# A change to a kernel

A Trainium2 kernel in Tile for eight cores. Each change is traced through the code before it is run; then its result is given, and at the end why.

## The inputs

From the reference program:

~~~python
D_MODEL = 1024
BATCH = 1
SEQ = 1024
DEPTH = 1
GRID_W = 64
CTX_LEN = 256
N_DIR = 2
N_BRANCH = 2
EPS = 1e-6
LRU_WIDTH = 1024
LRU_HEADS = 16
LRU_HEAD_DIM = LRU_WIDTH // LRU_HEADS
LRU_CONV = 4
LRU_C = 8.0
SSD_INNER = 2 * D_MODEL
SSD_HEAD_DIM = 64
SSD_HEADS = SSD_INNER // SSD_HEAD_DIM
SSD_GROUPS = 4
SSD_STATE = 128
SSD_CONV = 4
SSD_CHUNK = 128
SSD_CONV_DIM = SSD_INNER + 2 * SSD_GROUPS * SSD_STATE
FFN_DIM = 2816
FFN_CONV = 3
IN_SIZES = (LRU_WIDTH, LRU_WIDTH, SSD_INNER, SSD_CONV_DIM, N_DIR * SSD_HEADS, N_BRANCH * D_MODEL)
IN_DIM = 2 * LRU_WIDTH + SSD_INNER + SSD_CONV_DIM + N_DIR * SSD_HEADS + N_BRANCH * D_MODEL
kernel_name = "hybrid_rglru_ssd_convffn_dit"
~~~

The reference program's inputs, by name, type and shape, before any split over the cores:

~~~text
x: bfloat16 [1, 1024, 1024]
c: bfloat16 [1, 1024]
ctx: bfloat16 [1, 256, 1024]
c_ctx: bfloat16 [1024]
ada_w: bfloat16 [1, 1024, 6144]
ada_b: bfloat16 [1, 6144]
norm_mix_w: bfloat16 [1, 1024]
norm_ffn_w: bfloat16 [1, 1024]
w_in: bfloat16 [1, 1024, 9280]
lru_conv_w: bfloat16 [1, 4, 1024]
lru_conv_b: bfloat16 [1, 1024]
lru_wa: bfloat16 [1, 2, 16, 64, 64]
lru_ba: bfloat16 [1, 2, 1024]
lru_wx: bfloat16 [1, 2, 16, 64, 64]
lru_bx: bfloat16 [1, 2, 1024]
lru_lambda: bfloat16 [1, 2, 1024]
lru_proj: bfloat16 [1, 1024, 1024]
ssd_conv_w: bfloat16 [1, 4, 3072]
ssd_conv_b: bfloat16 [1, 3072]
ssd_dt_bias: bfloat16 [1, 2, 32]
ssd_a_log: bfloat16 [1, 2, 32]
ssd_d: bfloat16 [1, 32]
ssd_norm_w: bfloat16 [1, 2048]
ssd_proj: bfloat16 [1, 2048, 1024]
w_out: bfloat16 [1, 1024, 1024]
ffn_w_up: bfloat16 [1, 1024, 5632]
ffn_conv_w: bfloat16 [1, 3, 3, 2816]
ffn_conv_b: bfloat16 [1, 2816]
ffn_w_down: bfloat16 [1, 2816, 1024]
final_norm_w: bfloat16 [1024]
~~~

## The kernel

This version passes the check below.

~~~python
import concourse.bass as bass
from concourse import mybir
F32 = mybir.dt.float32
BF = mybir.dt.bfloat16
AF = mybir.ActivationFunctionType
OP = mybir.AluOpType
EPS = 1e-6
ALL = ("core_a", "core_b", "hbm")
GROUPS = [list(range(8))]
def input_shard_spec():
    return {
        "ada_w": (None, None, ALL),
        "ada_b": (None, ALL),
        "lru_conv_w": (None, None, ALL),
        "lru_conv_b": (None, ALL),
        "lru_wa": (None, None, ALL, None, None),
        "lru_ba": (None, None, ALL),
        "lru_wx": (None, None, ALL, None, None),
        "lru_bx": (None, None, ALL),
        "lru_lambda": (None, None, ALL),
        "ssd_dt_bias": (None, None, ALL),
        "ssd_a_log": (None, None, ALL),
        "ssd_d": (None, ALL),
        "ffn_conv_w": (None, None, None, ALL),
        "ffn_conv_b": (None, ALL),
    }
def kernel(tc, ins, outs):
    nc = tc.nc
    V, S, G, T, D = nc.vector, nc.scalar, nc.gpsimd, nc.tensor, nc.sync
    out = outs[0]
    pid = D.partition_id()
    const = tc.alloc_tile_pool(name="const", bufs=1)
    psp = tc.alloc_tile_pool(name="ps", bufs=8, space=bass.MemoryType.PSUM)
    def bank(shape, dt=F32, nm="bank"):
        return psp.tile(shape, dt, name=nm, tag="bank")
    def ct(shape, dt, nm, pool=None):
        return (pool or const).tile(shape, dt, name=nm, tag=nm)
    def memset(eng, ap, v):
        eng.memset(ap, v)
    w_ssdproj = const.tile([128, 16, 1024], BF, name="w_ssdproj", tag="w32")
    xown = ct([128, 1024], BF, "xown")
    fw_row = ct([128, 1024], BF, "fw_row")
    hpool = tc.alloc_tile_pool(name="hpool", bufs=1, side="right")
    hT = ct([128, 8, 1280], BF, "hT", hpool)
    NW = 1288
    W = ct([128, 8, NW], BF, "W", hpool)
    front = tc.alloc_tile_pool(name="front", bufs=1)
    ada = ct([128, 8, 768], BF, "ada", front)
    pa = ct([32, 128], BF, "pa")
    V.memset(pa[:], 0.0)
    D.dma_start(out=pa[0:8, :], in_=ins["c"][0, :].rearrange("(k p) -> k p", p=128))
    S.dma_start(out=pa[8:16, :], in_=ins["c_ctx"][:].rearrange("(k p) -> k p", p=128))
    D.dma_start(out=pa[16:22, :], in_=ins["ada_b"][0, :].rearrange("(k p) -> k p", p=128))
    S.dma_start(out=pa[22:30, :], in_=ins["norm_mix_w"][0, :].rearrange("(k p) -> k p", p=128))
    for kk in range(0, 8, 4):
        D.dma_start(out=ada[:, kk:kk + 4, :], in_=ins["ada_w"][0, kk * 128:(kk + 4) * 128, :].rearrange("(k p) c -> p k c", p=128))
    xst = []
    for i in range(5):
        xt = front.tile([128, 2, 1024], BF, name="xst", tag="xst", bufs=5)
        src = ins["ctx"][0] if i == 0 else ins["x"][0, (i - 1) * 256:i * 256, :]
        S.dma_start(out=xt[:], in_=src.rearrange("(i p) c -> p i c", p=128))
        xst += [xt[:, 0, :], xt[:, 1, :]]
    ZX, ZB = 4096, 6144
    g4 = pid // 2
    CXS, CB, CC, CLX, CZ, CLG, CGT, CDT = 0, 256, 384, 512, 640, 896, 1024, 1280
    w_in = ins["w_in"]
    def ldw(c0, off, n):
        D.dma_start(out=W[:, :, c0:c0 + n], in_=w_in[0, :, bass.ds(off, n)].rearrange("(k p) c -> p k c", p=128))
    ident = ct([128, 128], BF, "ident")
    V.memset(ident[:], 0.0)
    G.affine_select(out=ident[:], in_=ident[:], compare_op=OP.not_equal, fill=1.0, base=0, pattern=[[-1, 128]], channel_multiplier=1)
    ones32 = ct([128, 128], F32, "ones32")
    V.memset(ones32[:], 1.0)
    U32 = ct([128, 128], F32, "U32")
    G.affine_select(out=U32[:], in_=ones32[:], compare_op=OP.is_ge, fill=0.0, base=0, pattern=[[1, 128]], channel_multiplier=-1)
    L32 = ct([128, 128], F32, "L32")
    G.affine_select(out=L32[:], in_=ones32[:], compare_op=OP.is_ge, fill=0.0, base=0, pattern=[[-1, 128]], channel_multiplier=1)
    NEG = -1e30
    mask = ct([128, 2, 4, 128], BF, "mask")
    V.memset(mask[:], 0.0)
    G.affine_select(out=mask[:, 0], in_=mask[:, 0], compare_op=OP.is_ge, fill=NEG, base=0, pattern=[[0, 4], [1, 128]], channel_multiplier=-1)
    G.affine_select(out=mask[:, 1], in_=mask[:, 1], compare_op=OP.is_ge, fill=NEG, base=0, pattern=[[0, 4], [-1, 128]], channel_multiplier=1)
    selm = ct([128, 2, 8], F32, "selm")
    V.memset(selm[:], 0.0)
    for q in range(2):
        for sp in range(3):
            G.affine_select(out=selm[:, q], in_=selm[:, q], compare_op=OP.not_equal, fill=1.0, base=-8 * sp - 32 * q, pattern=[[-1, 8]], channel_multiplier=1)
    onesr = ct([128, 128], BF, "onesr")
    V.memset(onesr[:], 0.0)
    V.memset(onesr[0:1, :], 1.0)
    onesc = ct([128, 1], BF, "onesc")
    V.memset(onesc[:], 1.0)
    nhalf = ct([128, 16], F32, "nhalf")
    V.memset(nhalf[:], -0.5)
    def rsqrt_mean(dst, ssq, n, tmp):
        G.tensor_scalar(tmp, ssq, 1.0 / n, EPS, OP.mult, OP.add)
        G.tensor_tensor(dst, tmp, nhalf[:, 0:ssq.shape[1]], OP.pow)
    ET = mybir.EngineType
    front_order = tc.manual_schedule(engines={ET.PE, ET.Activation, ET.DVE, ET.Pool})
    front_order.__enter__()
    ssq = ct([128, 10], F32, "ssq")
    rtmp = ct([128, 10], F32, "rtmp")
    rstd = ct([128, 10], F32, "rstd")
    paT = ct([128, 32], F32, "paT")
    scT = ct([128, 8, 2], BF, "scT")
    sth = ct([128, 16], F32, "sth")
    mods_mine = ct([128, 12], F32, "mods_mine")
    mods = ct([128, 8, 12], F32, "mods")
    m48 = mods[:].rearrange("p r (t s) -> p (r t) s", s=2)
    pa_ps = bank([128, 32], BF)
    T.transpose(pa_ps[:], pa[:], ident[0:32, 0:32])
    V.tensor_copy(paT[:], pa_ps[:])
    S.activation(sth[:], paT[:, 0:16], AF.Tanh, scale=0.5)
    V.tensor_scalar(sth[:], sth[:], 0.5, 0.5, OP.mult, OP.add)
    V.tensor_tensor(scT[:].rearrange("p k s -> p s k"), sth[:].rearrange("p (s k) -> p s k", s=2), paT[:, 0:16].rearrange("p (s k) -> p s k", s=2), OP.mult)
    def sumsq(i):
        junk = front.tile([128, 1024], BF, name="junkA", bufs=1)
        S.activation(junk[:], xst[i], AF.Square, accum_out=ssq[:, i:i + 1])
    xns, tps = {}, {}
    def xscale(i, eng=None):
        rsqrt_mean(rstd[:, i:i + 2], ssq[:, i:i + 2], 1024.0, rtmp[:, i:i + 2])
        for j in (i, i + 1):
            xns[j] = front.tile([128, 1024], BF, name="xn", bufs=4)
            if eng is G:
                G.tensor_scalar(xns[j][:], xst[j], rstd[:, j:j + 1], 1.0, OP.mult, OP.mult)
            else:
                V.tensor_scalar(xns[j][:], xst[j], rstd[:, j:j + 1], None, OP.mult)
    def xtrans(j):
        tps[j] = bank([128, 8, 128], BF)
        for k in range(8):
            T.transpose(tps[j][:, k, :], xns[j][:, k * 128:(k + 1) * 128], ident[:])
    def xevac(j):
        V.tensor_copy(hT[:, :, j * 128:(j + 1) * 128], tps[j][:])
    AB = ct([128, 4, 8], F32, "AB")
    def modx(half):
        sl = slice(256 + half * 512, 768 + half * 512)
        for k in range(8):
            V.tensor_scalar(hT[:, k, sl], hT[:, k, sl], AB[:, 0, k:k + 1], AB[:, 2, k:k + 1], OP.mult, OP.add)
    for i in range(4):
        sumsq(i)
    mod_ps = bank([128, 6, 2])
    for t in range(6):
        for k in range(8):
            T.matmul(mod_ps[:, t, :], ada[:, k, t * 128:(t + 1) * 128], scT[:, k, :], start=(k == 0), stop=(k == 7))
    V.tensor_tensor(mods_mine[:].rearrange("p (t s) -> p t s", s=2), mod_ps[:], paT[:, 16:22].unsqueeze(2).to_broadcast([128, 6, 2]), OP.add)
    with tc.collective(replica_groups=GROUPS, shared_outs=[mods[:]], sems=1) as cc:
        inc = cc.remote_dma_broadcast_einops(mods[:], mods_mine[:], remote_sem=cc.sems[0], repeat="R p f -> S p R f")
        G.memset(W[0:1, 0, CDT:CDT + 4], 0.0)
        for hold in (w_ssdproj[0:1, 0, 0:4], xown[0:1, 0:4], fw_row[0:1, 0:4]):
            G.memset(hold, 0.0)
        ldw(CDT, pid * 4 + 7168, 4)
        ldw(CDT + 4, pid * 4 + 7200, 4)
        ldw(CGT, pid * 128 + 7232, 128)
        ldw(CGT + 128, pid * 128 + 8256, 128)
        ldw(CLX, pid * 128, 128)
        ldw(CB, g4 * 128 + ZB, 128)
        ldw(CXS, pid * 256 + ZX, 256)
        ldw(CC, g4 * 128 + ZB + 512, 128)
        NPB = 96
        pb = ct([NPB, 128], BF, "pb")
        V.memset(pb[:], 0.0)
        rows = []
        def ldrow(src, n):
            r = len(rows)
            rows.extend([0] * n)
            D.dma_start(out=pb[r:r + n, 0:src.shape[-1]], in_=src)
            return r
        scw = ins["ssd_conv_w"]
        scb = ins["ssd_conv_b"]
        R_LCW = ldrow(ins["lru_conv_w"][0], 4)
        R_XCW = ldrow(scw[0, :, bass.ds(pid * 256, 128)], 4)
        ldrow(scw[0, :, bass.ds(pid * 256 + 128, 128)], 4)
        ldrow(scw[0, :, bass.ds(g4 * 128 + 2048, 128)], 4)
        ldrow(scw[0, :, bass.ds(g4 * 128 + 2560, 128)], 4)
        R_LCB = ldrow(ins["lru_conv_b"][0:1, :], 1)
        R_BCB = ldrow(scb[0:1, bass.ds(g4 * 128 + 2048, 128)], 1)
        R_CCB = ldrow(scb[0:1, bass.ds(g4 * 128 + 2560, 128)], 1)
        R_BA = ldrow(ins["lru_ba"][0], 2)
        R_BX = ldrow(ins["lru_bx"][0], 2)
        R_LAM = ldrow(ins["lru_lambda"][0], 2)
        R_SNW = ldrow(ins["ssd_norm_w"][0, :].rearrange("(k p) -> k p", p=128), 16)
        R_NFW = ldrow(ins["norm_ffn_w"][0, :].rearrange("(k p) -> k p", p=128), 8)
        fcw = ins["ffn_conv_w"][0].rearrange("a b c -> (a b) c")
        R_FCW = ldrow(fcw[:, 0:128], 9)
        ldrow(fcw[:, 128:256], 9)
        ldrow(fcw[:, 256:352], 9)
        R_FCB = ldrow(ins["ffn_conv_b"][0:1, 0:128], 1)
        ldrow(ins["ffn_conv_b"][0:1, 128:256], 1)
        ldrow(ins["ffn_conv_b"][0:1, 256:352], 1)
        assert len(rows) <= NPB
        dtb = ct([128, 8], BF, "dtb")
        alog = ct([128, 8], BF, "alog")
        D.dma_start(out=dtb[:], in_=ins["ssd_dt_bias"][0].rearrange("a b -> (a b)").partition_broadcast(128))
        D.dma_start(out=alog[:], in_=ins["ssd_a_log"][0].rearrange("a b -> (a b)").partition_broadcast(128))
        dsk = ct([128, 4], BF, "dsk")
        D.dma_start(out=dsk[:], in_=ins["ssd_d"][0].partition_broadcast(128))
        brow = ct([128, 384], BF, "brow")
        V.memset(brow[:], 0.0)
        D.dma_start(out=brow[0:1, 0:256], in_=scb[0:1, bass.ds(pid * 256, 256)])
        D.dma_start(out=brow[0:1, 256:384], in_=scb[0:1, bass.ds(g4 * 128 + 2048, 128)])
        wg = ct([128, 2, 2, 128], BF, "wg")
        V.memset(wg[:], 0.0)
        for gi, nm in enumerate(("lru_wa", "lru_wx")):
            for h in range(2):
                D.dma_start(out=wg[h * 64:(h + 1) * 64, :, gi, h * 64:(h + 1) * 64], in_=ins[nm][0, :, h].rearrange("d i j -> i d j"))
        ldw(CZ, pid * 256 + 2048, 256)
        ldw(CLG, pid * 128 + 1024, 128)
        D.dma_start(out=w_ssdproj[:], in_=ins["ssd_proj"][0].rearrange("(k p) c -> p k c", p=128))
        D.dma_start(out=xown[:], in_=ins["x"][0, bass.ds(pid * 128, 128), :])
        D.dma_start(out=fw_row[:], in_=ins["final_norm_w"][:].partition_broadcast(128))
        xscale(0)
        xtrans(0)
        xtrans(1)
        for i in range(2, 6, 2):
            xscale(i)
            xevac(i - 2)
            xevac(i - 1)
            xtrans(i)
            xtrans(i + 1)
            sumsq(i + 2)
            sumsq(i + 3)
        xevac(4)
        xevac(5)
        xscale(6)
        cc.wait_inc(cc.sems[0], inc, acquire=[mods[:]])
    for s in range(2):
        V.scalar_tensor_tensor(AB[:, s, :], m48[:, 8:16, s], 1.0, paT[:, 22:30], OP.add, OP.mult)
        V.tensor_copy(AB[:, 2 + s, :], m48[:, 0:8, s])
    xtrans(6)
    xtrans(7)
    sumsq(8)
    sumsq(9)
    xscale(8, G)
    modx(0)
    xevac(6)
    S.copy(hT[:, :, 7 * 128:8 * 128], tps[7][:])
    xtrans(8)
    xtrans(9)
    xevac(8)
    xevac(9)
    modx(1)
    for k in range(8):
        S.activation(hT[:, k, 0:256], hT[:, k, 0:256], AF.Identity, scale=AB[:, 1, k:k + 1], bias=AB[:, 3, k:k + 1])
    nega = ct([128, 8], F32, "nega")
    front_order.__exit__(None, None, None)
    grow = ct([128, 2, 1024], BF, "grow")
    AB2 = ct([128, 2, 8], F32, "AB2")
    gtA = ct([128, 8, 256], BF, "gtA")
    ylA = ct([128, 8, 128], BF, "ylA")
    gA = ct([128, 8, 2, 128], BF, "gA")
    def a2a(dst, src, pattern):
        with tc.collective(replica_groups=GROUPS, shared_outs=[dst], sems=1) as cc:
            inc = cc.remote_dma_broadcast_einops(dst, src, remote_sem=cc.sems[0], rearrange=pattern)
            cc.wait_inc(cc.sems[0], inc, acquire=[dst])
    front.release()
    mix = tc.alloc_tile_pool(name="mix", bufs=1, reuse_waits="tile")
    wk = tc.alloc_tile_pool(name="wk", bufs=2, reuse_waits="tile")
    pe_order = tc.manual_schedule(engines={ET.PE, ET.Activation})
    pe_order.__enter__()
    sm = lambda nm, dt=F32, n=80: ct([128, n], dt, nm, mix)
    v4 = lambda t: t[:].rearrange("p (d i h) -> p d i h", d=2, i=10)
    gt = ct([128, 8, 256], BF, "gt", mix)
    xr = sm("xr")
    dtb2 = dtb[:].rearrange("p (d h) -> p d h", d=2)
    def gt_tile(i):
        ps = bank([128, 264])
        for k in range(8):
            T.matmul(ps[:], hT[:, k, i * 128:(i + 1) * 128], W[:, k, CGT:CGT + 264], start=(k == 0), stop=(k == 7))
        gf = wk.tile([128, 256], F32, name="gf", tag="e0")
        S.activation(gf[:], ps[:, 0:256], AF.Tanh, scale=0.5)
        V.tensor_scalar(gt[:, i - 2, :], gf[:], 0.5, 0.5, OP.mult, OP.add)
        V.tensor_tensor(v4(xr)[:, :, i, :], ps[:, 256:264].rearrange("p (d h) -> p d h", d=2), dtb2, OP.add)
    for i in range(2, 10):
        gt_tile(i)
    dt_ps = bank([128, 2, 8])
    for i in range(2):
        for k in range(8):
            T.matmul(dt_ps[:, i, :], hT[:, k, i * 128:(i + 1) * 128], W[:, k, CDT:CDT + 8], start=(k == 0), stop=(k == 7))
        V.tensor_tensor(v4(xr)[:, :, i, :], dt_ps[:, i, :].rearrange("p (d h) -> p d h", d=2), dtb2, OP.add)
    a2a(gtA[:], gt[:], "R p S f -> S p R f")
    pb_ps = bank([128, NPB], BF)
    T.transpose(pb_ps[:], pb[:], ident[0:NPB, 0:NPB])
    pbT = ct([128, NPB], F32, "pbT")
    V.tensor_copy(pbT[:], pb_ps[:])
    for q, base in ((0, 16), (1, 40)):
        gb_ = wk.tile([128, 8, 128], BF, name="gbc")
        G.tensor_copy(gb_[:], m48[:, base:base + 8, 0].unsqueeze(2).to_broadcast([128, 8, 128]))
        for half in range(2):
            ps = bank([128, 512])
            for k in range(4):
                T.matmul(ps[:, k * 128:(k + 1) * 128], gb_[:, half * 4 + k, :], ident[:], start=True, stop=True)
            S.copy(grow[:, q, half * 512:(half + 1) * 512], ps[:])
    SEG = [(0, 256, 2), (256, 512, 262), (768, 512, 774)]
    xp = ct([128, 5, 1288], BF, "xp", mix)
    for c0 in (0, 258):
        G.memset(xp[:, :, c0:c0 + (2 if c0 == 0 else 4)], 0.0)
    G.memset(xp[:, :, 1286:1288], 0.0)
    def proj1(col, si, seg, fn):
        t0, n, dst = seg
        ps = bank([128, 512])
        for k in range(8):
            T.matmul(ps[:, 0:n], W[:, k, col:col + 128], hT[:, k, t0:t0 + n], start=(k == 0), stop=(k == 7))
        fn(si, ps, n, dst)
    def proj(m, col, on, segs=None):
        for si, seg in enumerate(segs or SEG):
            proj1(col, si, seg, lambda si, ps, n, dst: on(xp[:, m, dst:dst + n], ps[:, 0:n]))
    glg = ct([128, 1024], BF, "glg", mix)
    def lgproj(half):
        proj1(CLG, half, SEG[1 + half], lambda si, ps, n, dst: S.activation(glg[:, si * 512:(si + 1) * 512], ps[:], AF.Gelu_apprx_tanh))
    proj(4, CLX, V.tensor_copy)
    ax, el, dtt, da = sm("ax"), sm("el"), sm("dtt"), sm("da")
    S.activation(nega[:], alog[:], AF.Exp)
    S.activation(ax[:], xr[:], AF.Abs)
    S.activation(el[:], ax[:], AF.Exp, scale=-1.0)
    lsa = ct([128, 2], F32, "lsa")
    lsb = ct([128, 2], F32, "lsb")
    c4 = ct([128, 2], F32, "c4")
    S.activation(lsa[:], pbT[:, R_LAM:R_LAM + 2], AF.Abs)
    S.activation(lsa[:], lsa[:], AF.Exp, scale=-1.0)
    S.activation(el[:], el[:], AF.Ln, bias=1.0)
    S.activation(lsa[:], lsa[:], AF.Ln, bias=1.0)
    V.scalar_tensor_tensor(dtt[:], xr[:], 0.0, el[:], OP.max, OP.add)
    for d in range(2):
        V.scalar_tensor_tensor(v4(da)[:, d], v4(dtt)[:, d], -1.0, nega[:, d * 4:(d + 1) * 4].unsqueeze(1).to_broadcast([128, 10, 4]), OP.mult, OP.mult)
    ldt = sm("ldt")
    V.tensor_scalar(ldt[:], dtt[:], 1e-18, None, OP.max)
    S.activation(ldt[:], ldt[:], AF.Ln)
    NDG = 20
    diag = ct([128, NDG, 128], BF, "diag", mix)
    for i in range(NDG):
        V.tensor_scalar(diag[:, i, :], ident[:], pbT[:, R_LCW + i:R_LCW + i + 1], None, OP.mult)
    V.tensor_scalar(lsb[:], pbT[:, R_LAM:R_LAM + 2], 0.0, 4.0, OP.min, OP.mult)
    V.scalar_tensor_tensor(c4[:], lsa[:], -4.0, lsb[:], OP.mult, OP.add)
    hb = ct([128, 4], F32, "hb")
    V.tensor_scalar(hb[:], pbT[:, R_BA:R_BA + 4], 0.5, None, OP.mult)
    V.scalar_tensor_tensor(AB2[:, 0, :], m48[:, 32:40, 0], 1.0, pbT[:, R_NFW:R_NFW + 8], OP.add, OP.mult)
    V.tensor_copy(AB2[:, 1, :], m48[:, 24:32, 0])
    for half in range(2):
        lgproj(half)
    u = ct([128, 1280], BF, "u", mix)
    for t0, n, dst in SEG:
        ps = bank([128, 512])
        for j in range(4):
            T.matmul(ps[:, 0:n], diag[:, j, :], xp[:, 4, dst + j - 2:dst + j - 2 + n], start=(j == 0), stop=(j == 3))
        V.tensor_scalar(u[:, t0:t0 + n], ps[:, 0:n], pbT[:, R_LCB:R_LCB + 1], None, OP.add)
    proj(2, CB, V.tensor_copy, SEG[0:1])
    hh = ct([128, 2, 1280], BF, "hh", mix)
    avs, ths, tis = [], [], []
    for d in range(2):
        tr = mix.tile([128, 1280], F32, name="tr")
        ti = mix.tile([128, 1280], BF, name="ti%d" % d)
        for t0, n, dst in SEG:
            ps = bank([128, 512])
            T.matmul(ps[:, 0:n], wg[:, d, 0, :], u[:, t0:t0 + n], start=True, stop=True)
            S.activation(tr[:, t0:t0 + n], ps[:, 0:n], AF.Tanh, scale=0.5, bias=hb[:, d:d + 1])
            ps = bank([128, 512])
            T.matmul(ps[:, 0:n], wg[:, d, 1, :], u[:, t0:t0 + n], start=True, stop=True)
            S.activation(ti[:, t0:t0 + n], ps[:, 0:n], AF.Tanh, scale=0.5, bias=hb[:, 2 + d:3 + d])
        av = ct([128, 1280], F32, "av%d" % d, mix)
        th = ct([128, 1280], BF, "th%d" % d, mix)
        S.activation(av[:], tr[:], AF.Exp, scale=c4[:, d:d + 1], bias=c4[:, d:d + 1])
        S.activation(th[:], tr[:], AF.Tanh, scale=c4[:, d:d + 1], bias=c4[:, d:d + 1])
        sq = mix.tile([128, 1280], BF, name="sq")
        (G if d == 0 else V).tensor_tensor(sq[:], av[:], av[:], OP.mult)
        V.scalar_tensor_tensor(th[:], sq[:], 1.0, th[:], OP.add, OP.mult)
        V.tensor_scalar(th[:], th[:], -0.25, 0.0, OP.mult, OP.max)
        V.scalar_tensor_tensor(ti[:], ti[:], 1.0, u[:], OP.add, OP.mult)
        avs.append(av)
        ths.append(th)
        tis.append(ti)
        if d == 0:
            proj(2, CB, V.tensor_copy, SEG[1:])
            proj(0, CXS, V.tensor_copy, SEG[0:1])
            cs_ps = bank([128, 160])
            T.matmul(cs_ps[:, 0:40], U32[:], da[:, 0:40], start=True, stop=True)
            T.matmul(cs_ps[:, 40:80], L32[:], da[:, 40:80], start=True, stop=True)
            T.matmul(cs_ps[:, 80:160], ones32[:], da[:], start=True, stop=True)
            cs, tot, wst, etot, lmc = sm("cs"), sm("tot"), sm("wst"), sm("etot"), sm("lmc")
            V.tensor_copy(cs[:], cs_ps[:, 0:80])
            S.activation(etot[:], cs_ps[:, 80:160], AF.Exp)
            V.tensor_tensor(tot[:], cs_ps[:, 80:160], cs[:], OP.subtract)
            S.activation(wst[:], tot[:], AF.Exp)
            V.tensor_tensor(wst[:], wst[:], dtt[:], OP.mult)
            V.tensor_tensor(lmc[:], ldt[:], cs[:], OP.subtract)
            ecs = sm("ecs")
            S.activation(ecs[:], cs_ps[:, 0:80], AF.Exp)
            spl = ct([128, 8, 24], BF, "spl", mix)
            spm = ct([128, 8, 56], BF, "spm", mix)
            G.memset(spm[:], 0.0)
            G.memset(spm[:, :, 0:24], 1.0)
            for q, src in enumerate((cs, lmc)):
                rv = src[:].rearrange("p (d i h) -> p d i h", d=2, i=10)[:, :, 2:10, :]
                for sp in range(3):
                    sv = (spl[:, :, sp * 8:(sp + 1) * 8] if q == 0 else spm[:, :, 32 + sp * 8:40 + sp * 8]).rearrange("p c (d h) -> p d c h", d=2)
                    for dd in range(2):
                        V.tensor_copy(sv[:, dd], rv[:, dd])
                        if sp < 2:
                            V.tensor_tensor(rv[:, dd], rv[:, dd], sv[:, dd], OP.subtract)
            csT = ct([128, 1024], BF, "csT", mix)
            lmT = ct([128, 1024], BF, "lmT", mix)
            G.memset(csT[:], 0.0)
            G.memset(lmT[:], 0.0)
    proj(0, CXS, V.tensor_copy, SEG[1:])
    proj(1, CXS + 128, V.tensor_copy)
    for d in range(2):
        av, ti, iu = avs[d], tis[d], ths[d]
        bq = mix.tile([128, 1280], BF, name="bq", tag="sq")
        S.activation(bq[:], ths[d][:], AF.Sqrt)
        V.tensor_tensor(iu[:], ti[:], bq[:], OP.mult)
        if d == 0:
            V.tensor_tensor_scan(hh[:, 0, :], av[:], iu[:], 0.0, OP.mult, OP.add)
        else:
            V.tensor_tensor_scan(hh[:, 1, 0:256][:, ::-1], av[:, 0:256][:, ::-1], iu[:, 0:256][:, ::-1], 0.0, OP.mult, OP.add)
            V.tensor_tensor_scan(hh[:, 1, 256:1280][:, ::-1], av[:, 256:1280][:, ::-1], iu[:, 256:1280][:, ::-1], hh[:, 1, 0:1], OP.mult, OP.add)
    for n, src, dst in ((24, spl, csT), (56, spm, lmT)):
        tq = bank([n, 1024], BF)
        for c in range(8):
            T.transpose(tq[:, c * 128:(c + 1) * 128], src[:, c, :], ident[:])
        V.tensor_copy(dst[0:n, :], tq[:])
    xB = ct([128, 10, 384], BF, "xB", mix)
    for i in range(10):
        base = 2 + i * 128 if i < 2 else 262 + (i - 2) * 128
        ps = bank([128, 384])
        T.matmul(ps[:], onesr[:], brow[:], start=True, stop=False, skip_group_check=True)
        for m in range(3):
            for j in range(4):
                T.matmul(ps[:, m * 128:(m + 1) * 128], xp[:, m, base + j - 2:base + j + 126], diag[:, 4 + m * 4 + j, :], start=False, stop=(j == 3), skip_group_check=True)
        S.activation(xB[:, i, :], ps[:], AF.Silu)
    proj(3, CC, S.copy, SEG[1:])
    yl = mix.tile([128, 1024], BF, name="yl", tag="u")
    ysum = hh[:, 0, 256:1280]
    V.tensor_tensor(ysum, hh[:, 0, 256:1280], hh[:, 1, 256:1280], OP.add)
    V.tensor_tensor(yl[:], ysum, glg[:], OP.mult)
    a2a(ylA[:], yl[:].rearrange("p (s f) -> p s f", s=8), "R p S f -> S p R f")
    v4e = v4(etot)
    v4w = v4(wst)
    prev = [mix.tile([128, 8, 256], BF, name="prev%d" % d, tag=("tr", "av0")[d]) for d in range(2)]
    xsv = xB[:, :, 0:256].rearrange("p i (h q) -> p i h q", h=4)
    orders = [list(range(10)), [1, 0] + list(range(9, 1, -1))]
    st = [None, None]
    def state_step(n):
        for d in range(2):
            i = orders[d][n]
            if i >= 2:
                S.copy(prev[d][:, i - 2, :], st[d][:])
            if n == 9:
                continue
            xw = wk.tile([128, 4, 64], BF, name="xw%d" % d, bufs=3)
            G.tensor_tensor(xw[:], xsv[:, i], v4w[:, d, i, :].unsqueeze(2).to_broadcast([128, 4, 64]), OP.mult)
            ps = bank([128, 256])
            T.matmul(ps[:], xB[:, i, 256:384], xw[:].rearrange("p h q -> p (h q)"), start=True, stop=True)
            new = wk.tile([128, 256], F32, name="st%d" % d)
            if st[d] is None:
                V.tensor_copy(new[:], ps[:])
            else:
                V.tensor_tensor(new[:].rearrange("p (h q) -> p h q", h=4), st[d][:].rearrange("p (h q) -> p h q", h=4), v4e[:, d, i, :].unsqueeze(2).to_broadcast([128, 4, 64]), OP.mult)
                V.tensor_tensor(new[:], new[:], ps[:], OP.add)
            st[d] = new
    BT = ct([128, 2, 1024], BF, "BT", mix)
    zs = mix.tile([128, 2, 1024], BF, name="zs", tag="gt")
    cbs = mix.tile([128, 8, 128], BF, name="cbs", tag="ti1")
    def btq(q, half):
        ps = bank([128, 512])
        base = 262 + half * 512
        for j in range(4):
            T.matmul(ps[:], diag[:, 4 + (2 + q) * 4 + j, :], xp[:, 2 + q, base + j - 2:base + j + 510], start=(j == 0), stop=(j == 3))
        rb = (R_BCB, R_CCB)[q]
        S.activation(BT[:, q, half * 512:(half + 1) * 512], ps[:], AF.Silu, bias=pbT[:, rb:rb + 1])
    def cbh(half):
        ps = bank([128, 4, 128])
        for c in range(4):
            cc_ = half * 4 + c
            T.matmul(ps[:, c, :], BT[:, 0, cc_ * 128:(cc_ + 1) * 128], BT[:, 1, cc_ * 128:(cc_ + 1) * 128], start=True, stop=True)
        V.tensor_copy(cbs[:, half * 4:(half + 1) * 4, :], ps[:])
    def zproj(t, half):
        proj1(CZ + t * 128, half, SEG[1 + half], lambda si, ps, n, dst: S.activation(zs[:, t, si * 512:(si + 1) * 512], ps[:], AF.Silu))
    dI = ct([128, 4, 128], BF, "dI", mix)
    V.tensor_tensor(dI[:], ident[:].unsqueeze(1).to_broadcast([128, 4, 128]), dsk[:].unsqueeze(2).to_broadcast([128, 4, 128]), OP.mult)
    gg = ct([128, 2, 1024], BF, "gg", mix)
    blocks = [(half, pr) for half in range(2) for pr in range(2)]
    MC = {}
    RB = {}
    av1b = []
    def rows_of(dh):
        if dh < 4:
            t = mix.tile([128, 1024], BF, name="rb%d" % dh, tag=("ti0", "sq", "th0", "th1")[dh])
            RB[dh] = t[:]
        elif dh < 6:
            if dh == 4:
                av1b.append(mix.tile([128, 2, 1024], BF, name="rb45", tag="av1"))
            RB[dh] = av1b[0][:, dh - 4, :]
        else:
            RB[dh] = XE[:, dh - 2, :]
        G.tensor_scalar(RB[dh], csT[:], selm[:, 0, dh:dh + 1], selm[:, 1, dh:dh + 1], OP.mult, OP.add)
    EV = lambda c: XE[:, c // 2, (c % 2) * 512:(c % 2 + 1) * 512]
    def offs(c):
        ps = bank([128, 512])
        for d in range(2):
            T.matmul(ps[:, d * 256:(d + 1) * 256], BT[:, 1, c * 128:(c + 1) * 128], prev[d][:, c, :], start=True, stop=True)
        e4 = EV(c).rearrange("p (d h q) -> p d h q", d=2, h=4)
        V.tensor_tensor(e4, ps[:].rearrange("p (d h q) -> p d h q", d=2, h=4), v4(ecs)[:, :, 2 + c, :].unsqueeze(3).to_broadcast([128, 2, 4, 64]), OP.mult)
    def ssd_args(b):
        half, pr = blocks[b]
        for hq in range(2):
            h = pr * 2 + hq
            es = []
            for d in range(2):
                dh = d * 4 + h
                ps = bank([128, 512])
                T.matmul(ps[:], ident[:], mask[:, d].rearrange("p c l -> p (c l)"), start=True, stop=False, skip_group_check=True)
                for c in range(4):
                    cs_ = slice((half * 4 + c) * 128, (half * 4 + c + 1) * 128)
                    T.matmul(ps[:, c * 128:(c + 1) * 128], lmT[:, cs_], RB[dh][:, cs_], start=False, stop=(c == 3), skip_group_check=True)
                e = wk.tile([128, 512], BF, name="e%d" % d)
                S.activation(e[:], ps[:], AF.Exp)
                es.append(e)
            mt = wk.tile([128, 4, 128], BF, name="mt%d" % hq)
            mf = mt[:].rearrange("p c l -> p (c l)")
            V.tensor_tensor(mf, es[0][:], es[1][:], OP.add)
            V.tensor_tensor(mf, mf, cbs[:, half * 4:(half + 1) * 4, :].rearrange("p c l -> p (c l)"), OP.mult)
            MC[b, hq] = mt
    def ssd_y(b):
        half, pr = blocks[b]
        yp = bank([128, 4, 128])
        for c in range(4):
            for d in range(2):
                T.matmul(yp[:, c, :], EV(half * 4 + c)[:, d * 256 + pr * 128:d * 256 + (pr + 1) * 128], ident[:], start=(c == 0 and d == 0), stop=False, skip_group_check=True)
        for c in range(4):
            for hq in range(2):
                hc = (pr * 2 + hq) * 64
                T.matmul(yp[hq * 64:(hq + 1) * 64, c, :], xB[:, 2 + half * 4 + c, hc:hc + 64], MC[b, hq][:, c, :], start=False, stop=False, skip_group_check=True)
                T.matmul(yp[hq * 64:(hq + 1) * 64, c, :], xB[:, 2 + half * 4 + c, hc:hc + 64], dI[:, pr * 2 + hq, :], start=False, stop=True, skip_group_check=True)
        V.tensor_tensor(gg[:, pr, half * 512:(half + 1) * 512], yp[:].rearrange("p c l -> p (c l)"), zs[:, pr, half * 512:(half + 1) * 512], OP.mult)
    fill = [lambda: btq(0, 0), lambda: btq(1, 0), lambda: btq(0, 1), lambda: btq(1, 1), lambda: (cbh(0), zproj(0, 0)), lambda: cbh(1), lambda: zproj(1, 0), lambda: zproj(0, 1), lambda: zproj(1, 1), lambda: None]
    XE = None
    for n in range(10):
        state_step(n)
        fill[n]()
        if n == 3:
            XE = mix.tile([128, 6, 1024], BF, name="XE", tag="xp")
        if n < 8:
            rows_of(n)
    for k in range(16):
        G.tensor_scalar(w_ssdproj[:, k, :], w_ssdproj[:, k, :], pbT[:, R_SNW + k:R_SNW + k + 1], 1.0, OP.mult, OP.mult)
    hpool.release()
    r1 = tc.alloc_tile_pool(name="r1", bufs=1, side="right", reuse_waits="tile")
    w_lruproj = r1.tile([128, 8, 1024], BF, name="w_lruproj", tag="w16")
    w_out = ct([128, 8, 1024], BF, "w_outt", r1)
    D.dma_start(out=w_lruproj[:], in_=ins["lru_proj"][0].rearrange("(k p) c -> p k c", p=128))
    D.dma_start(out=w_out[:], in_=ins["w_out"][0].rearrange("(k p) c -> p k c", p=128))
    for c in range(4):
        offs(c)
    ssd_args(0)
    ssd_args(1)
    ssd_y(0)
    for c in range(4, 8):
        offs(c)
    ssd_args(2)
    ssd_y(1)
    ssd_args(3)
    ssd_y(2)
    ssd_y(3)
    a2a(gA[:], gg[:].rearrange("p t (s f) -> p t s f", s=8), "R p t S f -> S p R t f")
    wk.release()
    mix.release()
    late = tc.alloc_tile_pool(name="late", bufs=1)
    w_up = ct([128, 8, 704], BF, "w_up", late)
    D.dma_start(out=w_up[:, :, 0:352], in_=ins["ffn_w_up"][0, :, bass.ds(pid * 352, 352)].rearrange("(k p) c -> p k c", p=128))
    D.dma_start(out=w_up[:, :, 352:704], in_=ins["ffn_w_up"][0, :, bass.ds(pid * 352 + 2816, 352)].rearrange("(k p) c -> p k c", p=128))
    upad = ct([128, 3, 18, 66], BF, "upad", late)
    pe_order.__exit__(None, None, None)
    late_order = tc.manual_schedule(engines={ET.PE, ET.Activation, ET.DVE, ET.Pool})
    late_order.__enter__()
    for e in (0, 17):
        G.memset(upad[:, :, e, :], 0.0)
    for e in (0, 65):
        G.memset(upad[:, :, :, e:e + 1], 0.0)
    hsl = lambda half: slice(half * 512, (half + 1) * 512)
    mm = ct([128, 1024], F32, "mm", late)
    acc = ct([128, 1024], F32, "acc", late)
    mb = ct([128, 1024], BF, "mb", late)
    mT = ct([128, 8, 128], BF, "mT", late)
    for k in range(8):
        V.tensor_tensor(w_out[:, k, :], w_out[:, k, :], grow[:, 0, :], OP.mult)
    for half in range(2):
        ps = bank([128, 512])
        for r in range(8):
            T.matmul(ps[:], ylA[:, r, :], w_lruproj[:, r, hsl(half)], start=(r == 0), stop=(r == 7))
        V.tensor_tensor(mm[:, hsl(half)].rearrange("p (r f) -> p r f", r=4), ps[:].rearrange("p (r f) -> p r f", r=4), gtA[:, half * 4:(half + 1) * 4, 0:128], OP.mult)
    gsq = ct([128, 8, 2, 128], BF, "gsq", late)
    sq_ps = bank([128, 4])
    for g in range(4):
        S.activation(gsq[:, 2 * g:2 * g + 2], gA[:, 2 * g:2 * g + 2], AF.Square)
    gss = ct([128, 4], F32, "gss", late)
    gtm = ct([128, 4], F32, "gtm", late)
    grs = ct([128, 4], F32, "grs", late)
    def merge(half):
        hs = hsl(half)
        V.tensor_tensor(acc[:, hs].rearrange("p (r f) -> p r f", r=4), acc[:, hs].rearrange("p (r f) -> p r f", r=4), gtA[:, half * 4:(half + 1) * 4, 128:256], OP.mult)
        V.tensor_tensor(mb[:, hs], acc[:, hs], mm[:, hs], OP.add)
    def transpose4(q, src):
        tp = bank([128, 4, 128], BF)
        for k in range(4):
            kk = q * 4 + k
            T.transpose(tp[:, k, :], src[:, kk * 128:(kk + 1) * 128], ident[:])
        return tp
    for half in range(2):
        hs = hsl(half)
        for g in range(4):
            ps = bank([128, 512])
            for n in range(4):
                r, t = g * 2 + n // 2, n % 2
                T.matmul(ps[:], gA[:, r, t, :], w_ssdproj[:, r * 2 + t, hs], start=(n == 0), stop=(n == 3))
            if half == 0 and g == 0:
                for gi in range(4):
                    for n in range(4):
                        T.matmul(sq_ps[:, gi:gi + 1], gsq[:, 2 * gi + n // 2, n % 2, :], onesc[:], start=(n == 0), stop=(n == 3))
                V.tensor_scalar(gss[:], sq_ps[:], 1.0 / 512.0, EPS, OP.mult, OP.add)
                G.tensor_tensor(grs[:], gss[:], nhalf[:, 0:4], OP.pow)
            if g == 0:
                S.activation(acc[:, hs], ps[:], AF.Copy, scale=grs[:, 0:1])
            else:
                V.scalar_tensor_tensor(acc[:, hs], ps[:], grs[:, g:g + 1], acc[:, hs], OP.mult, OP.add)
        if half == 0:
            merge(0)
    w_dnA = const.tile([128, 8, 2, 1024], BF, name="w_dnA", tag="w32")
    w_dnB = r1.tile([128, 8, 1024], BF, name="w_dnB", tag="w16")
    wd = ins["ffn_w_down"][0].rearrange("(r q) c -> r q c", q=352)
    D.dma_start(out=w_dnB[0:96, :, :], in_=wd[:, 256:352, :].rearrange("r p c -> p r c"))
    xps = [bank([128, 512]) for half in range(2)]
    tp0 = transpose4(0, mb)
    S.copy(mT[:, 0:4, :], tp0[:])
    merge(1)
    for half in range(2):
        T.matmul(xps[half][:], ident[:], xown[:, hsl(half)], start=True, stop=False, skip_group_check=True)
    for k in range(4):
        for half in range(2):
            T.matmul(xps[half][:], mT[:, k, :], w_out[:, k, hsl(half)], start=False, stop=False, skip_group_check=True)
    tp1 = transpose4(1, mb)
    S.copy(mT[:, 4:8, :], tp1[:])
    for c0, c1 in ((0, 512), (512, 768), (768, 1024)):
        half = c0 // 512
        for k in range(4, 8):
            T.matmul(xps[half][:, c0 - half * 512:c1 - half * 512], mT[:, k, :], w_out[:, k, c0:c1], start=False, stop=(k == 7), skip_group_check=True)
    jk = ct([128, 2, 512], BF, "jk", late)
    x1h = ct([128, 1024], BF, "x1h", late)
    x1f = ct([128, 1024], F32, "x1f", late)
    h2 = [ct([128, 4, 128], BF, "h2%d" % q, late) for q in range(2)]
    h2A = [ct([128, 8, 4, 128], BF, "h2A%d" % q, late) for q in range(2)]
    b2 = ct([128, 8], BF, "b2", late)
    ubias = ct([128, 6], F32, "ubias", late)
    rdiag = ct([128, 128], BF, "rdiag", late)
    s1 = ct([128, 3], F32, "n1s", late)
    s2 = ct([128, 1], F32, "n1t", late)
    n1 = ct([128, 1], F32, "n1r", late)
    V.tensor_copy(b2[:], AB2[:, 1, :])
    jf = jk[:].rearrange("p a b -> p (a b)")
    for i, (c0, c1) in enumerate(((0, 512), (512, 768), (768, 1024))):
        half = c0 // 512
        pv = xps[half][:, c0 - half * 512:c1 - half * 512]
        S.activation(jf[:, c0:c1], pv, AF.Square, scale=1.0 / 32.0, accum_out=s1[:, i:i + 1])
        V.tensor_copy(x1h[:, c0:c1], pv)
        if i == 1:
            V.scalar_tensor_tensor(s1[:, 0:1], s1[:, 0:1], EPS, s1[:, 1:2], OP.add, OP.add)
    MS = (128, 128, 96)
    ub_ps = bank([128, 6])
    for uv in range(2):
        for m in range(3):
            c0 = uv * 352 + m * 128
            for k in range(8):
                T.matmul(ub_ps[0:MS[m], uv * 3 + m:uv * 3 + m + 1], w_up[:, k, c0:c0 + MS[m]], b2[:, k:k + 1], start=(k == 0), stop=(k == 7))
    with tc.collective(replica_groups=GROUPS, shared_outs=[h2A[0][:], h2A[1][:]], sems=2) as cc:
        incs = []
        V.tensor_tensor(s2[:], s1[:, 0:1], s1[:, 2:3], OP.add)
        G.tensor_tensor(n1[:], s2[:], nhalf[:, 0:1], OP.pow)
        V.tensor_scalar(rdiag[:], ident[:], n1[:], None, OP.mult)
        for q in range(2):
            tp = bank([128, 4, 128])
            for k in range(4):
                kk = q * 4 + k
                T.matmul(tp[:, k, :], x1h[:, kk * 128:(kk + 1) * 128], rdiag[:], start=True, stop=True)
            if q == 0:
                S.copy(h2[q][:], tp[:])
            else:
                V.tensor_copy(h2[q][:], tp[:])
            incs.append(cc.remote_dma_broadcast_einops(h2A[q][:], h2[q][:], remote_sem=cc.sems[q], repeat="R p k f -> S p R k f"))
        warm = bank([128, 512])
        for k in range(13):
            T.matmul(warm[:], ident[:], x1h[:, 0:512], start=True, stop=True)
        V.tensor_copy(ubias[:, 0:2], ub_ps[:, 0:2])
        V.tensor_copy(ubias[:, 3:5], ub_ps[:, 3:5])
        V.tensor_copy(ubias[0:96, 2:3], ub_ps[0:96, 2:3])
        V.tensor_copy(ubias[0:96, 5:6], ub_ps[0:96, 5:6])
        for k in range(8):
            V.tensor_scalar(w_up[:, k, :], w_up[:, k, :], AB2[:, 0, k:k + 1], None, OP.mult)
        for half in range(2):
            S.copy(x1f[:, hsl(half)], xps[half][:])
        for q in range(2):
            cc.wait_inc(cc.sems[q], incs[q], acquire=[h2A[q][:]])
    G.memset(w_dnA[0:1, 0, 0, 0:2], 0.0)
    for t in range(2):
        D.dma_start(out=w_dnA[:, :, t, :], in_=wd[:, t * 128:t * 128 + 128, :].rearrange("r p c -> p r c"))
    fdiag = ct([128, 9, 128], BF, "fdiag", r1)
    for i in range(9):
        V.tensor_scalar(fdiag[:, i, :], ident[:], pbT[:, R_FCW + 9 + i:R_FCW + 10 + i], None, OP.mult)
    vv = ct([128, 3, 1024], BF, "vv", late)
    glu = [ct([128, 1024], BF, "glu%d" % m, late) for m in range(3)]
    gluA = [ct([128, 8, 128], BF, "gluA%d" % m, late) for m in range(3)]
    ug = ct([128, 2, 512], BF, "ug", late)
    G.memset(glu[2][96:128, :], 0.0)
    def up_mm(ps, m, uv, half, ks):
        M = MS[m]
        c0 = uv * 352 + m * 128
        for k in ks:
            T.matmul(ps[0:M, :], w_up[:, k, c0:c0 + M], h2A[k // 4][:, half * 4:(half + 1) * 4, k % 4, :], start=(k == 0), stop=(k == 7))
    def up_evac(ps, m, uv, half):
        M = MS[m]
        bias = ubias[0:M, uv * 3 + m:uv * 3 + m + 1]
        if uv == 0:
            S.activation(upad[0:M, m, 1 + half * 8:9 + half * 8, 1:65], ps[0:M, :].rearrange("p (a b) -> p a b", b=64), AF.Identity, bias=bias)
        else:
            S.activation(vv[0:M, m, hsl(half)], ps[0:M, :], AF.Identity, bias=bias)
    def gelu(m, half, src):
        M = MS[m]
        S.activation(ug[0:M, half, :], src, AF.Gelu_apprx_tanh, bias=pbT[0:M, R_FCB + m:R_FCB + m + 1])
    def gmul(m, half):
        M = MS[m]
        V.tensor_tensor(glu[m][0:M, hsl(half)], ug[0:M, half, :], vv[0:M, m, hsl(half)], OP.mult)
    def send(m):
        a2a(gluA[m][:], glu[m][:].rearrange("p (s f) -> p s f", s=8), "R p S f -> S p R f")
    def up(m, uv):
        for half in range(2):
            ps = bank([128, 512])
            up_mm(ps, m, uv, half, range(8))
            up_evac(ps, m, uv, half)
    caccs = {m: ct([128, 16, 64], F32, "cacc%d" % m, late) for m in (2, 0)}
    def tap(m, j):
        M = MS[m]
        src = upad[0:M, m, j // 3:j // 3 + 16, j % 3:j % 3 + 64]
        w = pbT[0:M, R_FCW + m * 9 + j:R_FCW + m * 9 + j + 1]
        ca = caccs[m][0:M]
        if j == 0:
            V.tensor_scalar(ca, src, w, None, OP.mult)
        else:
            V.scalar_tensor_tensor(ca, src, w, ca, OP.mult, OP.add)
    cflat = lambda m, half: caccs[m][0:MS[m], half * 8:(half + 1) * 8, :].rearrange("p a b -> p (a b)")
    pss = [bank([128, 512]) for half in range(2)]
    for ks in (range(0, 4), range(4, 8)):
        for half in range(2):
            up_mm(pss[half], 2, 0, half, ks)
            if 7 in ks:
                up_evac(pss[half], 2, 0, half)
    up(0, 0)
    up(1, 0)
    up(2, 1)
    for j in range(9):
        tap(2, j)
    for half in range(2):
        gelu(2, half, cflat(2, half))
    up(0, 1)
    up(1, 1)
    cps = [bank([128, 512]) for half in range(2)]
    for half in range(2):
        for j in range(9):
            dy, dx = j // 3, j % 3
            T.matmul(cps[half][:].rearrange("p (a b) -> p a b", b=64), fdiag[:, j, :], upad[:, 1, half * 8 + dy:half * 8 + dy + 8, dx:dx + 64], start=(j == 0), stop=(j == 8))
    for j in range(3):
        tap(0, j)
    for half in range(2):
        gmul(2, half)
    send(2)
    for j in range(3, 9):
        tap(0, j)
    for half in range(2):
        gelu(0, half, cflat(0, half))
    for half in range(2):
        gmul(0, half)
    with tc.collective(replica_groups=GROUPS, shared_outs=[gluA[0][:], gluA[1][:]], sems=2) as cc:
        incs = []
        for m in range(2):
            if m == 1:
                for half in range(2):
                    gelu(1, half, cps[half][:])
                    gmul(1, half)
            incs.append(cc.remote_dma_broadcast_einops(gluA[m][:], glu[m][:].rearrange("p (s f) -> p s f", s=8), remote_sem=cc.sems[m], rearrange="R p S f -> S p R f"))
        for m in range(2):
            cc.wait_inc(cc.sems[m], incs[m], acquire=[gluA[m][:]])
    yps = [bank([128, 512]) for half in range(2)]
    for t in (2, 0):
        M = MS[t]
        for n in range(16):
            r, half = n // 2, n % 2
            T.matmul(yps[half][:], gluA[t][0:M, r, :], (w_dnA[:, r, t, hsl(half)] if t < 2 else w_dnB[0:96, r, hsl(half)]), start=(t == 2 and r == 0), stop=False, skip_group_check=True)
    x2 = ct([128, 1024], F32, "x2", late)
    q1 = ct([128, 3], F32, "n2s", late)
    q2 = ct([128, 1], F32, "n2t", late)
    n2 = ct([128, 1], F32, "n2r", late)
    for i, (c0, c1) in enumerate(((0, 512), (512, 768), (768, 1024))):
        half = c0 // 512
        pv = yps[half][:, c0 - half * 512:c1 - half * 512]
        for r in range(8):
            T.matmul(pv, gluA[1][:, r, :], w_dnA[:, r, 1, c0:c1], start=False, stop=(r == 7), skip_group_check=True)
        V.tensor_tensor(x2[:, c0:c1], pv, grow[:, 1, c0:c1], OP.mult)
        V.tensor_tensor(x2[:, c0:c1], x2[:, c0:c1], x1f[:, c0:c1], OP.add)
        S.activation(jk[:].rearrange("p a b -> p (a b)")[:, c0:c1], x2[:, c0:c1], AF.Square, scale=1.0 / 32.0, accum_out=q1[:, i:i + 1])
        if i == 1:
            V.scalar_tensor_tensor(q1[:, 0:1], q1[:, 0:1], EPS, q1[:, 1:2], OP.add, OP.add)
    V.tensor_tensor(q2[:], q1[:, 0:1], q1[:, 2:3], OP.add)
    G.tensor_tensor(n2[:], q2[:], nhalf[:, 0:1], OP.pow)
    yo = [ct([128, 512], BF, "yo%d" % q, late) for q in range(2)]
    yA = [late.tile([128, 8, 512], BF, name="yA%d" % q, tag="h2A%d" % q) for q in range(2)]
    ov = out[0].rearrange("(r p) c -> p r c", p=128)
    with tc.collective(replica_groups=GROUPS, shared_outs=[yA[0][:], yA[1][:]], sems=2) as cc:
        incs = []
        for q in range(2):
            V.scalar_tensor_tensor(yo[q][:], x2[:, hsl(q)], n2[:], fw_row[:, hsl(q)], OP.mult, OP.mult)
            incs.append(cc.remote_dma_broadcast_einops(yA[q][:], yo[q][:], remote_sem=cc.sems[q], repeat="R p f -> S p R f"))
        for q in range(2):
            cc.wait_inc(cc.sems[q], incs[q], acquire=[yA[q][:]])
            D.dma_start(out=ov[:, :, hsl(q)], in_=yA[q][:])
    late_order.__exit__(None, None, None)
    late.release()
    r1.release()
    psp.release()
    const.release()
~~~

## The check

Each version is built for the chip and then run in the instruction-level simulator with its race detector on. The run must end, and the outputs must be finite and agree with the reference within bounds. A version can fail by a data race, a semaphore race, a deadlock, NaN or inf, wrong values, a read of memory that it has not written, or a refusal by the build. The simulator fills memory that was never written with NaN and refuses most reads of bytes that still belong to an earlier tile. Tile gives a tile its slot at its first write; tiles of one tag take their slots in the order in which the code first writes them, while other ready work may be reordered; a deadlock over slots is found when the kernel is built. The race detector takes semaphore waits and drains, with what follows from them, as order. Queue order serves between TensorE's matmuls and transposes, except in the row-tile case below; on another engine it does not order a compute instruction's write after an earlier compute instruction's read, whatever the distance. It also counts as data races, when nothing orders them, two engines on one PSUM bank and 32-partition quadrant, reads included; two matmuls from different row tiles of one tiling mode into one bank and quadrant; and two Pool instructions in which different Q7 cores both read or both write the same 16 partitions, the cores being counted from each operand's start partition. A wait on an engine's compute instruction covers its earlier compute instructions. Most reads of SBUF or PSUM bytes last written under another tensor's name are refused, padding included.

## Change 1, to the kernel above

~~~diff
--- before.py
+++ after.py
@@ -1,5 +1,6 @@
 import concourse.bass as bass
 from concourse import mybir
+from concourse.replica_groups import PhysicalAddress, get_dma_mask_from_physical, logical_to_physical_core_id
 F32 = mybir.dt.float32
 BF = mybir.dt.bfloat16
 AF = mybir.ActivationFunctionType
@@ -810,15 +811,26 @@
     yo = [ct([128, 512], BF, "yo%d" % q, late) for q in range(2)]
     yA = [late.tile([128, 8, 512], BF, name="yA%d" % q, tag="h2A%d" % q) for q in range(2)]
     ov = out[0].rearrange("(r p) c -> p r c", p=128)
+    for q in range(2):
+        V.scalar_tensor_tensor(yo[q][:], x2[:, hsl(q)], n2[:], fw_row[:, hsl(q)], OP.mult, OP.mult)
+    late_order.__exit__(None, None, None)
     with tc.collective(replica_groups=GROUPS, shared_outs=[yA[0][:], yA[1][:]], sems=2) as cc:
-        incs = []
+        for arm in tc.SwitchCoreId([ET.Pool], n=256):
+            rank = arm.logical % 8
+            base = arm.logical - rank
+            phys = [logical_to_physical_core_id(base + r, arm.node_id_4, trn_type="TRN2") for r in range(8)]
+            masks = [get_dma_mask_from_physical(phys[r], phys[0]) for r in range(8)]
+            if rank:
+                to = PhysicalAddress.from_phys(phys[0], node_id=arm.node_id_4)
+                for q in range(2):
+                    cc.remote_dma(yA[q][:, rank, :], yo[q][:], remote_sem=cc.sems[q], pid=to.pnc, routing_id=to.rid, dma_engine_mask=masks[rank])
+            else:
+                cc.wait_entry_barrier(synchronizes=[yA[0][:], yA[1][:]])
+                for q in range(2):
+                    cc.wait_inc(cc.sems[q], sum(bin(m).count("1") for m in masks[1:]), acquire=[yA[q][:]])
         for q in range(2):
-            V.scalar_tensor_tensor(yo[q][:], x2[:, hsl(q)], n2[:], fw_row[:, hsl(q)], OP.mult, OP.mult)
-            incs.append(cc.remote_dma_broadcast_einops(yA[q][:], yo[q][:], remote_sem=cc.sems[q], repeat="R p f -> S p R f"))
-        for q in range(2):
-            cc.wait_inc(cc.sems[q], incs[q], acquire=[yA[q][:]])
-            D.dma_start(out=ov[:, :, hsl(q)], in_=yA[q][:])
-    late_order.__exit__(None, None, None)
+            D.dma_start(out=ov[:, 0:1, hsl(q)], in_=yo[q][:].unsqueeze(1))
+            D.dma_start(out=ov[:, 1:8, hsl(q)], in_=yA[q][:, 1:8, :])
     late.release()
     r1.release()
     psp.release()
~~~

### Trace

1. Hunks in order.
- The import hunk adds three helper names. It touches no buffer.
- The tail hunk hoists the two `V.scalar_tensor_tensor(yo[q][:], ...)` writes above the collective and moves `late_order.__exit__` up behind them.
- It replaces two `cc.remote_dma_broadcast_einops(yA[q][:], yo[q][:], ...)` calls with a per-core switch on Pool. Ranks 1 to 7 send `yo[q]` into `yA[q][:, rank, :]` of core `phys[0]`; rank 0 waits for the entry barrier and then on `cc.sems[0]` and `cc.sems[1]`.
- It splits each output DMA: `ov[:, 0:1, hsl(q)]` from `yo[q]`, and `ov[:, 1:8, hsl(q)]` from `yA[q][:, 1:8, :]`. Tags touched include `h2A0` and `h2A1`. No PSUM bank is touched.

2. The hoisted `yo` writes. Trip q=0 writes `yo[0]` from `x2[:, 0:512]`, `n2` and `fw_row[:, 0:512]`; q=1 does the same with columns 512 to 1023. `x2` is complete after the three-slice loop, and `n2` comes from the Pool `pow` above. Operands are SBUF tensors with a [128,1] pointer scalar, which the Vector engine accepts. All accesses are tracked, so Tile places the semaphores. Each `yo` is written once under its own name and read by a remote DMA and a local DMA, reads only. This closes.

3. The scheduling exit. `late_order` forced PE, Activation, DVE and Pool order. After its exit the only remaining work is the collective, with the switch and the sync-queue DMAs. Could the switch move ahead of the `yo` writes? `cc.remote_dma(..., yo[q][:], ...)` reads `yo[q]`, which is a tracked dependency inside the block. This closes for the sending arms.

4. Rank arithmetic. For `arm.logical` = 0, `rank` = 0 and `base` = 0. For 3, `rank` = 3, `base` = 0, and the destination slice is `yA[q][:, 3, :]`. For 7, it is `yA[q][:, 7, :]`. For 13, `rank` = 5 and `base` = 8. Each sender writes [128, 512] bf16 from `yo[q]`, also [128, 512]. Slices 1 to 7 are disjoint and slice 0 is never sent, which matches the split `0:1` and `1:8`. Shapes agree: `yo[q][:].unsqueeze(1)` is [128, 1, 512], like `ov[:, 0:1, 0:512]`.

5. Semaphore count on rank 0. It waits for `sum(bin(m).count("1") for m in masks[1:])`, one per engine named in each of seven masks. Sender `rank` uses `masks[rank]`, computed by the same expression. The Trainium skill says each participating engine's last descriptor posts one increment to the semaphore after its data, so a popcount sum is consistent with seven senders if all masked engines take part. Each q has its own semaphore, so q=0's increments cannot satisfy q=1's wait. The remote-DMA helper's exact increment is not printed, so nothing further rests on it.

6. Reuse of slots on rank 0. `yA[0]` takes the slot of `h2A[0]`, tag `h2A0`, whose last readers are the `up_mm` matmuls. Can a peer overwrite them early? Rank 0 calls `cc.wait_entry_barrier(synchronizes=[yA[0][:], yA[1][:]])`; the sending side's participation lies inside `cc.remote_dma`, whose body is not printed. Besides that, every peer's send depends on its final `x2`, which depends on `gluA[1]` received from rank 0, and that was produced after rank 0's up projection in `up(1, 1)`. By data dependence the old readers have finished. The suspected overwrite closes.

7. Who writes `yA` on rank 0? Seven remote DMAs fill `yA[q][:, 1:8, :]`, and `wait_inc(..., acquire=[yA[q][:]])` precedes the output DMA. Slice 0 is neither written nor read. On rank 0, each byte read under `yA` has a writer under `yA`.

8. Who writes `yA` on rank 3? Its arm runs `if rank:` and issues two remote DMAs whose destination is `phys[0]`, so the bytes land in rank 0's SBUF. No core targets rank 3: every sender's `pid` and `routing_id` come from `phys[0]`. Rank 3 has no local write to `yA` and no `wait_inc` in its arm. The same holds for ranks 1, 2, 4, 5, 6 and 7.

9. Is the output DMA limited to rank 0? The loop
`for q in range(2):` with `D.dma_start(out=ov[:, 1:8, hsl(q)], in_=yA[q][:, 1:8, :])` stands after the arms, at the level of the collective, not under `else`. The sync queue executes it on all eight cores. On rank 3 it reads `yA[0][:, 1:8, :]`, 7*512*2 = 7168 bytes per partition.

10. What do those bytes hold on rank 3? `yA[0]` is declared with tag `h2A0`, `bufs=1`, so it has the slot of `h2A[0]`. Both are 8*512 elements of bf16, 8192 bytes per partition. The earlier broadcast filled that slot on every core under the name `h2A0`: `cc.remote_dma_broadcast_einops(h2A[q][:], h2[q][:], ...)`. Nothing renewed the bytes on rank 3 under `yA0`. The read therefore takes bytes last written under another tensor's name, which the check refuses. The removed broadcast had `repeat="R p f -> S p R f"`, which filled all eight slices on every receiver; that coverage went with it.

11. Could the collective's declaration supply the missing write? `shared_outs=[yA[0][:], yA[1][:]]` names destinations, and Tile may treat it as a build-time write for slot ownership. That satisfies dependency tracking but puts no data in rank 3's memory. The simulator judges by writes that happen, and none happens there.

12. Output values. Even without the refusal, ranks 1 to 7 would put their own `yo` in rows 0 to 127 of their `out` and stale normalised activations in the rest. Whether those seven outputs are compared is not printed. The refused read comes before any comparison.

13. Weighing. Rank 0's path appears consistent: disjoint slices, separate semaphores, matching counts. The fault certain on every schedule is the unguarded sync DMA on seven cores reading `yA[q][:, 1:8, :]` over leftover `h2A` bytes. Second is a wrong-value comparison on those cores. Least likely is a build or semaphore objection to the hand-written sends. The forecast is a refused read of another tile's data.

Verdict before the run: it reads memory that it has not written, or goes out of bounds (chance of passing: 14 in 100).

### Result

The version read memory that it had not written, or went out of bounds.

~~~text
concourse.bass_interp.WorkerFailure: Worker process crashed during simulation: 4 (exit code 1), 5 (exit code 1), 7 (exit code 1), 8 (exit code 1)
Worker 4 raised RuntimeError: Attempt to read data for sbuf tensor yA0_2300 (id: 235) accessed memory that's potentially conflicting with
- h2A0_1906 (line 38, id: 210)
(The other workers' errors are in this exception's `raised`, and on stderr.)
~~~

## Trying a fix

Steps 8 to 10 found it. `yA0_2300` in the message is `yA[0]`, and `h2A0_1906`, line 38, id 210, is the earlier tile in its slot. The read belongs under `else`, where rank 0 alone acquires `yA[q]`; since the switch covers Pool only, `G` must issue it.

~~~diff
--- before.py
+++ after.py
@@ -829,7 +829,7 @@
                 for q in range(2):
                     cc.wait_inc(cc.sems[q], sum(bin(m).count("1") for m in masks[1:]), acquire=[yA[q][:]])
+                    G.dma_start(out=ov[:, 1:8, hsl(q)], in_=yA[q][:, 1:8, :])
         for q in range(2):
             D.dma_start(out=ov[:, 0:1, hsl(q)], in_=yo[q][:].unsqueeze(1))
-            D.dma_start(out=ov[:, 1:8, hsl(q)], in_=yA[q][:, 1:8, :])
     late.release()
     r1.release()
~~~

Only rank 0 now reads `yA[q]`, after the arm's own count, so no core reads leftover `h2A` bytes. Rows 128 to 1023 of `out` stay unwritten on ranks 1 to 7, which fails if all eight outputs are compared. The refusal may also have hidden a wrong count from the masks or a race on the sends. Those unknowns keep the forecast only a little above even. Chance of passing: 57 in 100.

The patched version passed the check.

The pass confirms that the unguarded read was the fault, and that this check does not need rows 128 to 1023 of `out` on ranks 1 to 7. It does not prove the sends on a chip, where the patched version was not run. The patch cures the fault and keeps the gather. It gives up the sync queue for slices 1 to 7. A switch that also covered the sync engine might have kept that queue, but it was not tried.

## Why change 1 failed

The rule, from the check's text, is that most reads of SBUF or PSUM bytes last written under another tensor's name are refused, on any core, and the output DMA's read is one of them. A slot handed on by a shared tag gets its new contents only from a write that lands in that core's memory, whether that core or a peer issues it. Before the change, the `repeat=` broadcast filled all eight slices of `yA[q]` on every core, and the acquire ordered the output DMA behind it.

The trace in hindsight. Steps 8 to 10 decided it, and their 7168 and 8192 bytes recompute correctly. Step 1 is false where "rank 0 waits for the entry barrier and then on" the two semaphores: `cc.wait_inc` executes nothing by default, and the DMAs that read `yA` carry the waits. In the failing version these stood after the join, where the wait is for the largest count over the arms, padded on ranks 1 to 7, so those cores were not held up for good. In the patched version the reader is inside the arm and waits for that arm's count.

Steps 5 and 6 rested partly on helper bodies that are not printed. The patched version keeps the same sends, masks and barrier, and its pass settles them for the simulator. Step 11's "may treat it as a build-time write" was a guess. Step 12 left open whether all seven other outputs are compared. The patched version leaves most of their rows unwritten and passes, so a full comparison of them is ruled out.

To carry over. When a broadcast to all cores becomes a gather to one, check every later read of the receive tile that still runs on the other cores. If that tile reuses a tag's slot, those cores read the earlier tile's bytes under a new name. If its bytes were never written there, they read uninitialised memory.
